# A change to a kernel

A Trainium2 kernel in raw Bass. Each change is traced through the code before it is run; then its result is given, and at the end why.

## The inputs

From the reference program:

~~~python
D_MODEL = 1024
BATCH = 1
SEQ = 256
DEPTH = 1
N_MIXERS = 3
N_LAYERS_A = len(range(0, DEPTH, N_MIXERS))
N_LAYERS_B = len(range(1, DEPTH, N_MIXERS))
N_LAYERS_C = len(range(2, DEPTH, N_MIXERS))
DEEPNORM_ALPHA = (2.0 * DEPTH) ** 0.25
DEEPNORM_BETA = (8.0 * DEPTH) ** -0.25
LN_EPS = 1e-5
A_HEADS = 8
A_HEAD_DIM = D_MODEL // A_HEADS
MOBA_BLOCK = 256
MOBA_TOPK = 3
MOBA_Q_CHUNK = 16
REL_BUCKETS = 32
REL_MAX_DIST = 128
B_GROUPS = 8
B_WIDTH = 2 * D_MODEL
B_CHUNK = 128
C_HEADS = 4
C_KEY_DIM = D_MODEL // 2
C_VAL_DIM = D_MODEL
C_DK = C_KEY_DIM // C_HEADS
C_DV = C_VAL_DIM // C_HEADS
C_GATE_RANK = 16
C_GATE_NORMALIZER = 16.0
C_CHUNK = 64
C_IN_WIDTH = 2 * C_KEY_DIM + 2 * C_VAL_DIM + C_GATE_RANK
N_EXPERTS = 32
TOP_K = 4
D_EXPERT = D_MODEL
SWIGLU_LIMIT = 7.0
SWIGLU_ALPHA = 1.702
MOE_ROW_BLOCK = 128
MIX_WIDTH = D_MODEL
HGRN_WIDTH = MIX_WIDTH // 2
HGRN_HEADS = 4
HGRN_HEAD_DIM = HGRN_WIDTH // HGRN_HEADS
CONV_WIDTH = MIX_WIDTH - HGRN_WIDTH
CONV_K = 3
def setup_inputs(seed=0):
    out = dict(first_inputs(seed))
    for name, value in second_inputs(seed + 1).items():
        if name != "x":
            out[name + "_2"] = value
    return out
def setup_inputs(seed=0):
    import zlib
    import numpy as np
    out = dict(_drawn_inputs(seed))
    spreads = {}
    factors = {'moe_b_gate_up': 8.0, 'moe_b_down': 7.851, 'hgrn_norm_g_2': 2.713}
    for name, (base, spread) in spreads.items():
        noise = np.random.default_rng([zlib.crc32(name.encode()), seed]).standard_normal(out[name].shape)
        drawn = base * np.exp(spread * noise) if base else spread * noise
        out[name] = __import__('jax').numpy.asarray(drawn.astype(out[name].dtype))
    for name, factor in factors.items():
        out[name] = (out[name] * factor).astype(out[name].dtype)
    return out
~~~

## The kernel

This version passes the check below. Parts that the changes do not touch are left out, as marked.

~~~python
from contextlib import ExitStack
import numpy as np
import concourse.bass as bass
from concourse import mybir
P = 128
T, D = 256, 1024
NT = T // P
KC = D // P
H = 8
N_EXP, TOPK, FE = 32, 4, 1024
CAP = 64
ITEMS = N_EXP + (T * TOPK - N_EXP) // CAP + 1
ICOLS = ITEMS + 1
HG = 4
CB = 4
FF = 2816
FB = FF // P
UPG = FB // 2
LEVELS = (1, 2, 4, 8, 16, 32, 64)
ALPHA = 2.0 ** 0.25
LN_EPS, RMS_EPS = 1e-5, 1e-6
# ... lines 22 to 25 left out
SLOTS = 8
# ... lines 27 to 67 left out
def build(nc, x, rel_bias, a_w_in, a_w_out, ln_g, ln_b, w_router, b_router, w_gu, b_gu, w_down, b_down,
# ... lines 69 to 72 left out
    with ExitStack() as ctx:
        def sb(name, shape, dt=f32):
            return ctx.enter_context(nc.sbuf_tensor(name, shape, dt))
        def sem(name):
            return ctx.enter_context(nc.semaphore(name))
        ring = sb("ring", [P, SLOTS * SLOT])
        cst = sb("cst", [P, CONSTS])
        vrow_a = sb("vrow_a", [P, P])
        vrow_b = sb("vrow_b", [36, P])
        vcol = sb("vcol", [P, 164])
        arena = sb("arena", [P, 18640])
        bank = [ctx.enter_context(nc.psum_tensor(f"bank{b}", [P, 512], f32)) for b in range(8)]
# ... lines 85 to 94 left out
        def slot(s, a):
            return ring[:, s * SLOT:(s + 1) * SLOT].rearrange("p (a b) -> p a b", a=a)
        ident, ones = const("ident"), const("ones")
        roots = [(n, 1) for n in range(6)] + [(6, 2 * HG)] + [(n + 7, 1) for n in range(7, 13)]
        variance, inv_root, newton = at(18560, 24), at(18584, 24), at(18608, 24)
        x_tok = at(0, NT, D)
# ... lines 101 to 111 left out
        rel_tab = at(14912, 512, rows=H)
        bucket_sb = at(15424, 512, rows=32)
        behind_sb = at(15936, 512, rows=H)
        relb_sb = at(16448, H, rows=32)
        stats = at(16460, NT, 2, 6)
        moments = at(16484, NT, 2)
        row_g = at(16512, D)
        row_b = at(17536, D)
        h1 = at(4096, NT, D)
# ... lines 121 to 160 left out
        x2 = at(0, NT, D)
# ... lines 162 to 165 left out
        q2 = at(6160, HG, T)
        lf = at(7184, HG, T)
        k2 = at(8208, HG, T)
        cum = at(9232, HG, T)
        cum2 = at(10256, HG, T)
        v2 = at(11280, NT, 512)
        sg2 = at(12304, NT, 512)
        zl = at(13328, HG, T)
        kl = at(14352, HG, T)
        ql = at(15376, HG, T)
# ... lines 176 to 184 left out
        gb = scratch(2560, CB, T)
        o_tok = at(13328, NT, 512)
        mixT = at(4112, HG, T)
        x3 = at(6160, NT, D)
        aT = at(8208, FB, T)
# ... lines 190 to 192 left out
        ss2 = at(16408, 16)
        sq_sum = at(16424, 16)
        y_out = at(2048, NT, D)
        x_in, const_in, rel_in, vrow_in = sem("x_in"), sem("const_in"), sem("rel_in"), sem("vrow_in")
        attn_w = [sem(f"attn_w{s}") for s in range(SLOTS)]
        moe_w = [sem(f"moe_w{s}") for s in range(6)]
        w2_in = [sem(f"w2_in{s}") for s in range(W2_SLOTS)]
# ... lines 200 to 202 left out
        rel_ps, rel_ready = sem("rel_ps"), sem("rel_ready")
        vcol_ps, vcol_ready = sem("vcol_ps"), sem("vcol_ready")
        xT_ps, xT_act, xT_dve = sem("xT_ps"), sem("xT_act"), sem("xT_dve")
        proj_ps, proj_act, proj_dve = sem("proj_ps"), sem("proj_act"), sem("proj_dve")
# ... lines 207 to 209 left out
        out_ps, h1_ready = sem("out_ps"), sem("h1_ready")
# ... lines 211 to 222 left out
        y_ready, prod_ready, moe_done = sem("y_ready"), sem("prod_ready"), sem("moe_done")
        var_ready, rough_ready = sem("var_ready"), sem("rough_ready")
        x2_ready, xn_ready = sem("x2_ready"), sem("xn_ready")
        hT_ps, hT_act, hT_dve = sem("hT_ps"), sem("hT_act"), sem("hT_dve")
        f_abs, lf_ready, lfm_ready, k_ready = sem("f_abs"), sem("lf_ready"), sem("lfm_ready"), sem("k_ready")
        f_log = sem("f_log")
# ... lines 229 to 235 stand in the diff
                                                     sem("x3_ready"))
        x_sq, up_ps, up_ready, up_sig, a_ready = (sem("x_sq"), sem("up_ps"), sem("up_ready"), sem("up_sig"),
                                                  sem("a_ready"))
        cv_ready = sem("cv_ready")
        down_ps, down_sq, y_done, out_done = sem("down_ps"), sem("down_sq"), sem("y_done"), sem("out_done")
        dve_step, act_step = sem("dve_step"), sem("act_step")
# ... lines 242 to 250 left out
        w2_loads = []
# ... lines 252 to 269 left out
        w2_count, seen = [], [0] * W2_SLOTS
# ... lines 271 to 275 left out
        def _(sp):
            sp.dma_start(x_tok, x.rearrange("(t p) d -> p t d", p=P)).then_inc(x_in, 16)
            sp.dma_start(cst[:, :], consts[:, :]).then_inc(const_in, 16)
            for s in range(6):
                sp.dma_start(slot(s, KC), a_w_in[:, s * 512:(s + 1) * 512].rearrange("(c p) n -> p c n", p=P)
                             ).then_inc(attn_w[s], 16)
            for g in range(2):
                sp.dma_start(slot(6 + g, KC), a_w_out[:, g * 512:(g + 1) * 512].rearrange("(c p) n -> p c n", p=P)
                             ).then_inc(attn_w[6 + g], 16)
            def load_expert(e, wait_slot):
                for s in range(6):
                    wait_slot(s)
                    if s < 4:
                        src = w_gu[bass.ds(e, 1), s * 256:(s + 1) * 256, :].rearrange("o (c p) n -> p (o c) n", p=P)
                        dst = slot(s, 2)
                    else:
                        src = w_down[bass.ds(e, 1), (s - 4) * 512:(s - 3) * 512, :].rearrange(
                            "o (c p) n -> p (o c) n", p=P)
# ... lines 294 to 300 stand in the diff
            n_items = sp.value_load(item_exp[0:1, ICOLS:ICOLS + 1], min_val=1, max_val=ITEMS)
            with sp.Fori(1, ITEMS) as i:
                with sp.If(i < n_items):
                    e = sp.value_load(item_exp[0:1, bass.ds(i, 1)], min_val=0, max_val=N_EXP - 1)
                    load_expert(e, lambda s: sp.wait_ge(w_used[s], i))
            def wait_used(n):
# ... lines 307 to 313 stand in the diff
            for n, (s, parts) in enumerate(w2_loads):
                if n == 0:
                    continue
                if n >= W2_SLOTS:
                    wait_used(n - W2_SLOTS)
                for dst, src in parts:
                    sp.dma_start(dst, src).then_inc(w2_in[s], 16)
            for t in range(NT):
                sp.wait_ge(y_done, t + 1)
                sp.dma_start(out[t * P:(t + 1) * P, :], y_out[:, t, :]).then_inc(out_done, 16)
            sp.wait_ge(out_done, 16 * NT)
        @block.gpsimd
        def _(pool):
            pool.dma_start(bucket_sb, buckets[:, :]).then_inc(rel_in, 16)
            pool.dma_start(behind_sb, behind[:, :]).then_inc(rel_in, 16)
            pool.dma_start(relb_sb, rel_bias[:, :]).then_inc(rel_in, 16)
            fc = ffn_conv.rearrange("j (f p) -> (j f) p", p=P)
            pool.dma_start(vrow_a[:, :], fc[0:P, :]).then_inc(vrow_in, 16)
            pool.dma_start(vrow_b[0:4, :], fc[P:132, :]).then_inc(vrow_in, 16)
            for start, rows, src in ((4, 8, pre_mix_g), (12, 8, pre_ffn_g)):
                pool.dma_start(vrow_b[start:start + rows, :], src.rearrange("(c p) -> c p", p=P)).then_inc(vrow_in, 16)
            pool.dma_start(vrow_b[20:32, :], conv_w.rearrange("j (c p) -> (j c) p", p=P)).then_inc(vrow_in, 16)
            pool.dma_start(vrow_b[32:36, :], hgrn_g.rearrange("(c p) -> c p", p=P)).then_inc(vrow_in, 16)
            pool.dma_start(row_g, row(ln_g[0, :], D)).then_inc(ln0_in, 16)
            pool.dma_start(row_b, row(ln_b[0, :], D)).then_inc(ln0_in, 16)
            pool.wait_ge(rel_ready, 1)
            pool.dma_start(rel_rows[:, :], rel_tab).then_inc(rel_stored, 16)
            pool.wait_ge(rel_stored, 16)
            rel_t = rel_rows.tensor
            pool.dma_start(bias[:, :, 0:P], bass.AP(rel_t, P, [[1, P], [2 * T, H], [1, P]])).then_inc(bias_in, 16)
            pool.dma_start(bias[:, :, P:3 * P], bass.AP(rel_t, 0, [[1, P], [2 * T, H], [1, 2 * P]])
                           ).then_inc(bias_in, 16)
            pool.wait_ge(prob_ready, H)
            pool.wait_ge(pt_ps, H)
# ... lines 348 to 350 left out
                pool.dma_start(bgu[q * 32:(q + 1) * 32, :], b_gu[:, q * 512:(q + 1) * 512]).then_inc(moe_small_in, 16)
            pool.dma_start(bdown, b_down[:, :]).then_inc(moe_small_in, 16)
            pool.wait_ge(h1_ready, NT)
            pool.dma_start(row_g, row(ln_g[1, :], D)).then_inc(ln1_in, 16)
            pool.dma_start(row_b, row(ln_b[1, :], D)).then_inc(ln1_in, 16)
            pool.dma_start(lev, levels[:, :, :]).then_inc(lev_in, 16)
# ... lines 357 to 376 stand in the diff
                    b = 2 * t + g
# ... lines 378 to 386 stand in the diff
                g, half = divmod(r, 2)
# ... lines 388 to 397 stand in the diff
                if g < 4:
                    for j in range(2):
                        col = (2 * half + j) * P
                        for c in range(KC):
                            last = mm(bank[b][:, j * T:(j + 1) * T], w[:, c, col:col + P], xT[:, c, :],
                                      start=c == 0, stop=c == KC - 1)
                else:
                    for c in range(KC):
                        last = mm(bank[b][:, :], xT[:, c, half * P:(half + 1) * P], w[:, c, :],
                                  start=c == 0, stop=c == KC - 1)
# ... lines 408 to 416 left out
            def turn_probs(h):
# ... lines 418 to 421 left out
                for j in range(3):
                    last = turn(b[:, j * P:(j + 1) * P], p[:, j * P:(j + 1) * P])
                last.then_inc(pt_ps, 1)
            def values(h):
                pe.wait_ge(pt_ready, h + 1)
                if h >= 2:
                    pe.wait_ge(o_ready, h - 1)
                b, p = bank[4 + h % 2], probT[:, h % 2, :]
                mm(b[:, 0:T], v_tok[:, 0, h * P:(h + 1) * P], p[:, 0:T], start=True, stop=True)
                mm(b[:, P:T], v_tok[:, 1, h * P:(h + 1) * P], p[:, T:3 * P], start=False, stop=True,
                   skip_group_check=True).then_inc(o_ps, 1)
# ... lines 433 to 438 stand in the diff
                turn_probs(h)
                if h + 2 < H:
# ... lines 441 to 449 stand in the diff
                    last.then_inc(out_ps, 1)
            for t in range(NT):
                pe.wait_ge(h1_ready, t + 1)
                for g in range(2):
                    b = 4 + 2 * t + g
                    for j in range(4):
                        last = turn(bank[b][:, j * P:(j + 1) * P], h1[:, t, (4 * g + j) * P:(4 * g + j + 1) * P])
# ... lines 457 to 504 left out
            with pe.Fori(0, ITEMS) as i:
                with pe.If(i < n_items):
# ... lines 507 to 510 left out
                    for q in range(4):
                        half = q % 2
                        mm(bank[q // 2][half * 64:half * 64 + 64, :], bias_sel[:, q, :], bgu, start=True, stop=False)
                    for c in range(KC):
# ... lines 515 to 517 left out
                        for q in range(4):
                            half = q % 2
# ... lines 520 to 536 left out
                    for c in range(KC):
                        if c % 4 == 0:
                            pe.wait_ge(moe_w[4 + c // 4], i * 16 + 16)
                        lhs = actT[:, c % 4, (c // 4) * 64:(c // 4) * 64 + 64]
# ... lines 541 to 553 left out
            pe.drain().then_inc(moe_done, 1)
            def turn_tokens(src, ready, ps):
                for t in range(NT):
                    pe.wait_ge(*ready(t))
                for b in range(4):
                    for j in range(2):
                        for t in range(NT):
                            last = turn(bank[b][:, j * T + t * P:j * T + (t + 1) * P],
                                        src[:, t, (2 * b + j) * P:(2 * b + j + 1) * P])
                    last.then_inc(ps, 1)
            def w2_wait(n):
                pe.wait_ge(w2_in[w2_loads[n][0]], w2_count[n])
                return slot(w2_loads[n][0], KC)
            def channels(w, dst, col):
                for c in range(KC):
                    last = mm(dst, w[:, c, col:col + P], hT[:, c, :], start=c == 0, stop=c == KC - 1)
                return last
# ... lines 571 to 588 stand in the diff
                    else:
# ... lines 590 to 601 stand in the diff
                for b in range(2):
                    for j in range(4):
                        h, t = 2 * b + j // 2, j % 2
# ... lines 605 to 611 stand in the diff
            last.then_inc(lv_ps, 1)
            pe.wait_ge(lv_ready, len(LEVELS) + 2)
            pe.wait_ge(gb_ready, 2)
            pe.wait_ge(v_ready, 2)
            for h in range(HG):
                mm(bank[0][:, h * P:(h + 1) * P], att[:, 2 * h, :], v2[:, 0, h * P:(h + 1) * P], start=True, stop=True)
                mm(bank[1][:, h * P:(h + 1) * P], att[:, 2 * h + 1, :], v2[:, 1, h * P:(h + 1) * P],
                   start=True, stop=False)
# ... lines 620 to 642 stand in the diff
            pe.wait_ge(hT_dve, 8)
            for g in range(UPG):
                w = w2_wait(9 + g)
                for j in range(2):
                    f = 2 * g + j
                    if f >= 2:
                        pe.wait_ge(up_ready, f - 1)
# ... lines 650 to 667 stand in the diff
            copy = nc.scalar.copy
            activate = nc.scalar.activation
            def rough_root(n):
                c, k = roots[n]
                act.wait_ge(var_ready, n + 1)
                link(activate(inv_root[:, c:c + k], variance[:, c:c + k], ACT.Ln))
                activate(inv_root[:, c:c + k], inv_root[:, c:c + k], ACT.Exp, scale=-0.5).then_inc(rough_ready, 1)
# ... lines 675 to 678 left out
            for r in range(0, 12, 2):
                act.wait_ge(proj_ps, r + 1)
                src = bank[(4 + r) % 8][:, :]
                if r < 8:
                    dst, h = (qT, r) if r < 4 else (kT, r - 4)
                    scale = float(P) ** -0.5 if r < 4 else 1.0
                    activate(dst[:, 2 * h:2 * h + 2, :], src.rearrange("p (c n) -> p c n", c=2), ACT.Copy,
                             scale=scale).then_inc(proj_act, 1)
                else:
                    copy(v_tok[:, 0, (r - 8) // 2 * 512:((r - 8) // 2 + 1) * 512], src).then_inc(proj_act, 1)
# ... lines 689 to 724 left out
            with act.Fori(0, ITEMS) as i:
                with act.If(i < n_items):
                    act.wait_ge(hg_ready, i + 1)
                    activate(sig, hg, ACT.Sigmoid, scale=SWI_ALPHA).then_inc(sig_ready, 1)
# ... lines 729 to 740 left out
            for t in range(NT):
                act.wait_ge(x2_ready, t + 1)
                activate(unused(t * D, D), x2[:, t, :], ACT.Square, accum_out=ss[:, t:t + 1]).then_inc(x_sq, 1)
            rough_root(4)
            rough_root(5)
            for b in (0, 2):
                act.wait_ge(hT_ps, b + 1)
                for j in range(2):
                    c = 2 * b + j
                    activate(hT[:, c, :], bank[b][:, j * T:(j + 1) * T], ACT.Copy,
                             scale=vcol[:, 132 + c:133 + c]).then_inc(hT_act, 1)
            for b in range(2):
                act.wait_ge(hT_ps, 4 + b + 1)
                z = zl[:, 2 * b:2 * b + 2, :].rearrange("p c n -> p (c n)")
                activate(z, bank[b][:, :], ACT.Abs).then_inc(f_abs, 1)
                act.wait_ge(f_abs, b + 1)
                link(activate(z, z, ACT.Exp, scale=-1.0))
                activate(z, z, ACT.Ln, bias=1.0).then_inc(f_log, 1)
            for b in range(2):
                act.wait_ge(lfm_ready, b + 1)
                z = k2[:, 2 * b:2 * b + 2, :]
                activate(z, z, ACT.Exp).then_inc(k_ready, 1)
            for b in range(2):
                act.wait_ge(hT_ps, 6 + b + 1)
                activate(kl[:, 2 * b:2 * b + 2, :].rearrange("p c n -> p (c n)"), bank[2 + b][:, :], ACT.Sigmoid
                         ).then_inc(q_sig, 1)
            for t in range(NT):
                act.wait_ge(hT_ps, 8 + t + 1)
                copy(v2[:, t, :], bank[4 + t][:, :]).then_inc(v_ready, 1)
            for t in range(NT):
                act.wait_ge(hT_ps, 10 + t + 1)
# ... lines 772 to 779 stand in the diff
                    copy(dst[:, 2 * b:2 * b + 2, :].rearrange("p c n -> p (c n)"), bank[banks + b][:, :]
                         ).then_inc(done, 1)
# ... lines 782 to 789 stand in the diff
                for h in range(HG):
                    last = activate(unused((t * HG + h) * P, P), bank[t][:, h * P:(h + 1) * P], ACT.Square,
                                    accum_out=ss[:, 2 + t * HG + h:3 + t * HG + h])
            last.then_inc(o2_sq, 1)
            rough_root(6)
            for g in range(2):
# ... lines 796 to 802 stand in the diff
                    if n % count == 0:
# ... lines 804 to 811 stand in the diff
                act.wait_ge(x3_ready, t + 1)
                activate(unused(t * D, D), x3[:, t, :], ACT.Square, accum_out=ss2[:, 4 + t:5 + t]).then_inc(x_sq, 1)
            rough_root(9)
            rough_root(10)
            for b in (0, 2):
                act.wait_ge(hT_ps, 18 + b + 1)
                for j in range(2):
                    c = 2 * b + j
                    activate(hT[:, c, :], bank[b][:, j * T:(j + 1) * T], ACT.Copy,
                             scale=vcol[:, 140 + c:141 + c]).then_inc(hT_act, 1)
            def sigmoid_gate(f):
                act.wait_ge(cv_ready, f + 1)
                activate(sgt[:, f % 2, :], cv[:, f % 2, 0:T], ACT.Sigmoid).then_inc(up_sig, 1)
            for f in range(FB):
                act.wait_ge(up_ps, f + 1)
                if f >= 2:
                    act.wait_ge(a_ready, f - 1)
# ... lines 829 to 833 left out
            sigmoid_gate(FB - 1)
            act.wait_ge(down_ps, 1)
            squares_of((down_ps, lambda n: n // 2 + 1), 2, (0, 1, 2, 3), down_sq)
            rough_root(11)
            rough_root(12)
        @block.vector
# ... lines 840 to 854 stand in the diff
                    dst, h = (qT, r) if r < 4 else (kT, r - 4)
                    scale = float(P) ** -0.5 if r < 4 else 1.0
                    ts(dst[:, 2 * h:2 * h + 2, :], src.rearrange("p (c n) -> p c n", c=2), scale, None, ALU.mult
                       ).then_inc(proj_dve, 1)
                else:
                    dve.tensor_copy(v_tok[:, 1, (r - 9) // 2 * 512:((r - 9) // 2 + 1) * 512], src
                                    ).then_inc(proj_dve, 1)
# ... lines 862 to 867 left out
            def normalise(h):
                dve.wait_ge(exp_ready, h + 1)
                p = prob[:, h % 2, :]
                link(dve.reciprocal(prob_inv[:, h, :], prob_sum[:, h, :]))
                ts(p[:, 0:P], p[:, 0:P], prob_inv[:, h, 0:1], None, ALU.mult)
                ts(p[:, P:3 * P], p[:, P:3 * P], prob_inv[:, h, 1:2], None, ALU.mult).then_inc(prob_ready, 1)
            row_max(0)
            for h in range(H):
# ... lines 876 to 908 stand in the diff
                                bank[b][:, :].rearrange("p (c n) -> p c n", c=4)).then_inc(h1T_dve, 1)
            dve.wait_ge(logit_ps, 1)
            for t in range(NT):
                last = tt(logit[:, t, :], bank[0][:, t * N_EXP:(t + 1) * N_EXP], br, ALU.add)
            link(last)
# ... lines 914 to 916 left out
            ts(gate_s, top8[:, :, 0], -1.0, None, ALU.mult).then_inc(top_ready, 1)
# ... lines 918 to 949 left out
            tt(blocks, blocks, const("first", N_EXP), ALU.max).then_inc(blocks_ready, 1)
# ... lines 951 to 955 left out
            stt(owner, const("item"), span[:, 1:2], from_first, ALU.is_lt, ALU.mult).then_inc(owner_ready, 1)
# ... lines 957 to 974 left out
            with dve.Fori(0, ITEMS) as i:
                with dve.If(i < n_items):
# ... lines 977 to 979 left out
                    for t in range(NT):
                        last = ts(selg[:, t, :], places, item_place[:, t, bass.ds(i, 1)],
# ... lines 982 to 984 left out
                    ts(hg, bank[0][:, :], SWI_LIMIT, None, ALU.min).then_inc(hg_ready, 1)
                    ts(hu, bank[1][:, :], SWI_LIMIT, -SWI_LIMIT, ALU.min, ALU.max).then_inc(gu_read, 1)
                    select_bias(i + 1)
                    dve.wait_ge(gu_read, i + 2)
                    stt(hu, hu, 1.0, hg, ALU.add, ALU.mult).then_inc(prod_ready, 1)
                    dve.wait_ge(prod_ready, i + 1)
                    dve.wait_ge(sig_ready, i + 1)
# ... lines 992 to 1003 stand in the diff
                ts(xn[:, t, :], x2[:, t, :], r, None, ALU.mult).then_inc(xn_ready, 1)
            for b in (1, 3):
                dve.wait_ge(hT_ps, b + 1)
                for j in range(2):
                    c = 2 * b + j
                    ts(hT[:, c, :], bank[b][:, j * T:(j + 1) * T], vcol[:, 132 + c:133 + c], None, ALU.mult
                       ).then_inc(hT_dve, 1)
            marks = ql.rearrange("p h t -> p (h t)")
            link(dve.memset(marks, 1.0))
            link(dve.memset(marks[:, 0:HG * T:64], 0.0))
            link(dve.memset(att, 0.0))
            for b in range(2):
                dve.wait_ge(f_log, b + 1)
                cols = slice(2 * b, 2 * b + 2)
                dst = lf[:, cols, :].rearrange("p c n -> p (c n)")
                link(stt(dst, bank[b][:, :], 0.0, zl[:, cols, :].rearrange("p c n -> p (c n)"),
                         ALU.min, ALU.subtract))
                tt(k2[:, cols, :].rearrange("p c n -> p (c n)"), dst, bank[b][:, :], ALU.subtract
                   ).then_inc(lfm_ready, 1)
            flat = lf.rearrange("p h t -> p (h t)")
# ... lines 1024 to 1035 stand in the diff
                cols = slice(2 * b, 2 * b + 2)
                stt(q2[:, cols, :].rearrange("p c n -> p (c n)"), bank[2 + b][:, :], float(P) ** -0.5,
                    kl[:, cols, :].rearrange("p c n -> p (c n)"), ALU.mult, ALU.mult).then_inc(q_ready, 1)
            for t in range(NT):
                dve.wait_ge(g_sig, t + 1)
                tt(sg2[:, t, :], sg2[:, t, :], bank[6 + t][:, :], ALU.mult).then_inc(g_ready, 1)
            dve.wait_ge(q_ready, 2)
            dve.wait_ge(lev_in, 16)
            def keep(n):
                for b in range(2):
                    dve.wait_ge(lv_ps, 2 * n + b + 1)
                    mask = lev[:, n:n + 1, :].to_broadcast([P, 4, P]).bitcast(u32)
# ... lines 1048 to 1072 stand in the diff
            dve.wait_ge(gc_ready, 2)
            for b in range(2):
                dve.wait_ge(hT_ps, 16 + b + 1)
                cols = slice(2 * b, 2 * b + 2)
                link(tt(cm[:, cols, 2:T + 2], gc[:, cols, :], bank[4 + b][:, :].rearrange("p (c n) -> p c n", c=2),
                        ALU.mult))
            dve.wait_ge(lv_ps, 2 * n + 3)
            dve.tensor_copy(att2.rearrange("p h n -> p (h n)"), bank[2][:, :]).then_inc(lv_ready, 1)
            dve.wait_ge(gb_ready, 2)
            for j in range(3):
                for c in range(CB):
# ... lines 1084 to 1089 left out
            for c in range(CB):
                tt(gb[:, c, :], gb[:, c, :], gc[:, c, :], ALU.mult).then_inc(conv_ready, 1)
            dve.wait_ge(o2_sq, 1)
            dve.wait_ge(g_ready, 2)
            r = root(6, ss[:, 2:10], 1.0 / P, RMS_EPS)
            for t in range(NT):
                for h in range(HG):
                    cols = slice(h * P, (h + 1) * P)
# ... lines 1098 to 1100 left out
            def rms_residual(n, t, sums, banks, gain, base, dst, ready):
                link(tt(sq_sum[:, t:t + 1], sums[0], sums[1], ALU.add))
                r = root(n, sq_sum[:, t:t + 1], 1.0 / D, RMS_EPS)
                for g in range(2):
                    cols = slice(g * 512, (g + 1) * 512)
                    last = stt(dst[:, t, cols], bank[banks[g]][:, :], r, gain[:, cols],
                               ALU.mult, ALU.mult)
                link(last)
                tt(dst[:, t, :], dst[:, t, :], base[:, t, :], ALU.add).then_inc(ready, 1)
# ... lines 1110 to 1116 stand in the diff
                r = root(9 + t, ss2[:, 4 + t:5 + t], 1.0 / D, RMS_EPS)
                ts(xn[:, t, :], x3[:, t, :], r, None, ALU.mult).then_inc(xn_ready, 1)
            for b in (1, 3):
                dve.wait_ge(hT_ps, 18 + b + 1)
                for j in range(2):
                    c = 2 * b + j
                    ts(hT[:, c, :], bank[b][:, j * T:(j + 1) * T], vcol[:, 140 + c:141 + c], None, ALU.mult
# ... lines 1124 to 1127 left out
            for f in range(FB):
# ... lines 1129 to 1145 left out
                tt(aT[:, f, :], y[:, 1, :], sgt[:, f % 2, :], ALU.mult).then_inc(a_ready, 1)
# ... lines 1147 to 1173 left out
~~~

## The check

Each version is built for the chip and then run in the instruction-level simulator with its race detector on. The run must end, and the outputs must be finite and agree with the reference within bounds. A version can fail by a data race, a semaphore race, a deadlock, NaN or inf, wrong values, a read of memory that it has not written, or a refusal by the build. The simulator fills memory that was never written with NaN and refuses most reads of bytes that still belong to an earlier tile. The race detector takes semaphore waits and drains, with what follows from them, as order. Queue order serves between TensorE's matmuls and transposes, except in the row-tile case below; on another engine it does not order a compute instruction's write after an earlier compute instruction's read, whatever the distance. It also counts as data races, when nothing orders them, two engines on one PSUM bank and 32-partition quadrant, reads included; two matmuls from different row tiles of one tiling mode into one bank and quadrant; and two Pool instructions in which different Q7 cores both read or both write the same 16 partitions, the cores being counted from each operand's start partition. A wait on an engine's compute instruction covers its earlier compute instructions. Most reads of SBUF or PSUM bytes last written under another tensor's name are refused, padding included.

## Change 1, to the kernel above

~~~diff
--- before.py
+++ after.py
@@ -229,7 +229,7 @@
         q_sig, q_ready, g_sig, g_ready, v_ready = (sem("q_sig"), sem("q_ready"), sem("g_sig"), sem("g_ready"),
                                                    sem("v_ready"))
         gb_ready, gc_ready, ch_read, conv_ready = sem("gb_ready"), sem("gc_ready"), sem("ch_read"), sem("conv_ready")
-        dec_ready, z_ready, kl_ready, ql_ready = sem("dec_ready"), sem("z_ready"), sem("kl_ready"), sem("ql_ready")
+        dec_ready, z_ready, ql_ready = sem("dec_ready"), sem("z_ready"), sem("ql_ready")
         lv_ps, lv_ready, o2_ps, o2_sq, o2_ready = (sem("lv_ps"), sem("lv_ready"), sem("o2_ps"), sem("o2_sq"),
                                                    sem("o2_ready"))
         mT_ps, mT_ready, mix_ps, mix_sq, x3_ready = (sem("mT_ps"), sem("mT_ready"), sem("mix_ps"), sem("mix_sq"),
@@ -294,7 +294,7 @@
                         dst = slot(s, 4)
                     sp.dma_start(dst, src).then_inc(moe_w[s], 16)
             load_expert(0, lambda s: sp.wait_ge(proj_ps, 2 * (s + 1)))
-            sp.wait_ge(out_ps, 2)
+            sp.wait_ge(out_ps, 3)
             for dst, src in w2_loads[0][1]:
                 sp.dma_start(dst, src).then_inc(w2_in[W2_FIRST], 16)
             sp.wait_ge(items_ready, 1)
@@ -307,7 +307,7 @@
                 if n < 7:
                     sp.wait_ge(hT_ps, 4 + 2 * (n + 1))
                 elif n < 9:
-                    sp.wait_ge(mix_ps, 2 * (n - 7 + 1))
+                    sp.wait_ge(mix_ps, n - 4)
                 else:
                     sp.wait_ge(up_ps, 2 * (n - 9 + 1))
             sp.wait_ge(moe_done, 1)
@@ -357,20 +357,12 @@
             pool.wait_ge(x2_ready, NT)
             pool.dma_start(row_g, row(post_mix_g, D)).then_inc(post_in, 16)
             pool.dma_start(row_b, row(post_ffn_g, D)).then_inc(post_in, 16)
-            pool.wait_ge(k_ready, 2)
-            pool.wait_ge(q_ready, 2)
-            for n in range(len(LEVELS)):
-                pool.wait_ge(z_ready, n + 1)
-                pool.wait_ge(lv_ps, 2 * (n + 1))
-                pool.tensor_tensor(kl, k2, zl, ALU.mult).then_inc(kl_ready, 1)
         @block.tensor
         def _(pe):
             mm = pe.matmul
             def turn(dst, src, rows=P):
                 return pe.transpose(dst, src, ident[0:rows, 0:rows])
             pe.wait_ge(const_in, 16)
-            pe.wait_ge(rel_in, 48)
-            mm(bank[7][0:H, :], relb_sb, bucket_sb, start=True, stop=True).then_inc(rel_ps, 1)
             pe.wait_ge(x_in, 16)
             for t in range(NT):
                 for g in range(2):
@@ -378,9 +370,6 @@
                     for j in range(4):
                         last = turn(bank[b][:, j * P:(j + 1) * P], x_tok[:, t, (4 * g + j) * P:(4 * g + j + 1) * P])
                     last.then_inc(xT_ps, 1)
-            pe.wait_ge(vrow_in, 96)
-            turn(bank[6][:, 0:P], vrow_a[:, :])
-            turn(bank[6][:, P:P + 36], vrow_b[:, :], 36).then_inc(vcol_ps, 1)
             pe.wait_ge(xT_act, 2)
             pe.wait_ge(xT_dve, 2)
             for r in range(12):
@@ -388,10 +377,14 @@
                 b = (4 + r) % 8
                 if half == 0:
                     pe.wait_ge(attn_w[g], 16)
-                if r == 2:
-                    pe.wait_ge(vcol_ready, 1)
-                if r == 3:
-                    pe.wait_ge(rel_ready, 1)
+                if r == 9:
+                    pe.wait_ge(rel_in, 48)
+                    pe.wait_ge(proj_act, 3)
+                    mm(bank[0][0:H, :], relb_sb, bucket_sb, start=True, stop=True).then_inc(rel_ps, 1)
+                    pe.wait_ge(vrow_in, 96)
+                    pe.wait_ge(proj_dve, 3)
+                    turn(bank[1][:, 0:P], vrow_a[:, :])
+                    turn(bank[1][:, P:P + 36], vrow_b[:, :], 36).then_inc(vcol_ps, 1)
                 if r >= 8:
                     pe.wait_ge(proj_dve if r % 2 else proj_act, (r - 8) // 2 + 1)
                 w = slot(g, KC)
@@ -433,6 +426,7 @@
             pe.wait_ge(proj_act, 6)
             pe.wait_ge(proj_dve, 6)
             pe.wait_ge(bias_in, 32)
+            pe.wait_ge(vcol_ready, 1)
             scores(0)
             scores(1)
             for h in range(H):
@@ -441,9 +435,9 @@
                     scores(h + 2)
                 values(h)
             pe.wait_ge(o_ready, H)
-            for g in range(2):
-                pe.wait_ge(attn_w[6 + g], 16)
-                for t in range(NT):
+            for t in range(NT):
+                for g in range(2):
+                    pe.wait_ge(attn_w[6 + g], 16)
                     for h in range(H):
                         last = mm(bank[2 * g + t][:, :], oT[:, h, t * P:(t + 1) * P], slot(6 + g, KC)[:, h, :],
                                   start=h == 0, stop=h == H - 1)
@@ -571,18 +565,11 @@
             turn_tokens(xn, lambda t: (xn_ready, t + 1), hT_ps)
             pe.wait_ge(hT_act, 4)
             pe.wait_ge(hT_dve, 4)
-            for n in range(7):
+            for n in range(4):
                 w = w2_wait(n)
-                if n == 4:
-                    pe.wait_ge(lfm_ready, 2)
-                if n == 5:
-                    pe.wait_ge(q_ready, 2)
-                if n == 6:
-                    pe.wait_ge(v_ready, 2)
-                first = (0, 2, 4, 6, 0, 2, 4)[n]
                 for half in range(2):
-                    b = bank[first + half]
-                    if n in (2, 3):
+                    b = bank[2 * n + half]
+                    if n >= 2:
                         for c in range(KC):
                             last = mm(b[:, :], hT[:, c, half * P:(half + 1) * P], w[:, c, :],
                                       start=c == 0, stop=c == KC - 1)
@@ -590,12 +577,12 @@
                         for j in range(2):
                             last = channels(w, b[:, j * T:(j + 1) * T], (2 * half + j) * P)
                     last.then_inc(hT_ps, 1)
-            pe.wait_ge(k_ready, 2)
-            pe.wait_ge(q_ready, 2)
-            pe.wait_ge(g_ready, 2)
-            for n in range(1 + len(LEVELS)):
-                if n:
-                    pe.wait_ge(kl_ready, n)
+            def level(n):
+                if n == 0:
+                    pe.wait_ge(k_ready, 2)
+                    pe.wait_ge(q_ready, 2)
+                    pe.wait_ge(g_ready, 2)
+                else:
                     pe.wait_ge(ql_ready, n)
                     pe.wait_ge(lv_ready, n)
                 ks, qs = (k2, q2) if n == 0 else (kl, ql)
@@ -605,7 +592,20 @@
                         last = mm(bank[6 + b][:, j * P:(j + 1) * P], ks[:, h, t * P:(t + 1) * P],
                                   qs[:, h, t * P:(t + 1) * P], start=True, stop=True)
                     last.then_inc(lv_ps, 1)
-            pe.wait_ge(ql_ready, len(LEVELS) + 2)
+            done = 0
+            for n in range(4, 7):
+                w = w2_wait(n)
+                pe.wait_ge(*((lfm_ready, 2), (q_ready, 2), (v_ready, 2))[n - 4])
+                for half in range(2):
+                    for j in range(2):
+                        last = channels(w, bank[2 * (n - 4) + half][:, j * T:(j + 1) * T], (2 * half + j) * P)
+                        if j == 1:
+                            last.then_inc(hT_ps, 1)
+                        if 4 * (n - 4) + 2 * half + j >= 3 and done <= len(LEVELS):
+                            level(done)
+                            done += 1
+            assert done == 1 + len(LEVELS)
+            pe.wait_ge(ql_ready, len(LEVELS) + 1)
             pe.wait_ge(gc_ready, 2)
             for h in range(HG):
                 last = mm(bank[2][:, h * P:(h + 1) * P], kl[:, h, 0:P], ql[:, h, P:T], start=True, stop=True)
@@ -620,23 +620,29 @@
                 last = mm(bank[1][:, h * P:(h + 1) * P], att2[:, h, :], v2[:, 0, h * P:(h + 1) * P],
                           start=False, stop=True)
             last.then_inc(o2_ps, 1)
+            def mix(t, g, chunks):
+                w = slot(w2_loads[7 + g][0], KC)
+                for c in chunks:
+                    lhs = mixT[:, c, t * P:(t + 1) * P] if c < HG else gb[:, c - HG, t * P:(t + 1) * P]
+                    last = mm(bank[2 + 2 * t + g][:, :], lhs, w[:, c, :], start=c == HG, stop=c == HG - 1)
+                return last
+            pe.wait_ge(conv_ready, CB)
+            for g in range(2):
+                w2_wait(7 + g)
+                for t in range(NT):
+                    mix(t, g, range(HG, KC))
             pe.wait_ge(o2_ready, 1)
             for g in range(2):
                 for j in range(2):
                     for t in range(NT):
                         h = 2 * g + j
-                        last = turn(bank[(3, 6)[g]][:, j * T + t * P:j * T + (t + 1) * P],
+                        last = turn(bank[6 + g][:, j * T + t * P:j * T + (t + 1) * P],
                                     o_tok[:, t, h * P:(h + 1) * P])
                 last.then_inc(mT_ps, 1)
             pe.wait_ge(mT_ready, 4)
-            pe.wait_ge(conv_ready, CB)
-            for g in range(2):
-                w = w2_wait(7 + g)
-                for t in range(NT):
-                    for c in range(KC):
-                        lhs = mixT[:, c, t * P:(t + 1) * P] if c < HG else gb[:, c - HG, t * P:(t + 1) * P]
-                        last = mm(bank[2 * g + t][:, :], lhs, w[:, c, :], start=c == 0, stop=c == KC - 1)
-                    last.then_inc(mix_ps, 1)
+            for t in range(NT):
+                for g in range(2):
+                    mix(t, g, range(HG)).then_inc(mix_ps, 1)
             pe.wait_ge(x3_ready, NT)
             turn_tokens(xn, lambda t: (xn_ready, NT + t + 1), hT_ps)
             pe.wait_ge(hT_act, 8)
@@ -650,18 +656,25 @@
                     b = bank[4 + f % 2]
                     channels(w, b[:, 0:T], j * P)
                     channels(w, b[:, T:2 * T], 256 + j * P).then_inc(up_ps, 1)
-            for c in range(FB):
+            def down(c, t):
+                w = slot(w2_loads[9 + UPG + c // 4][0], 4)
+                for g in range(2):
+                    last = mm(bank[2 * t + g][:, :], aT[:, c, t * P:(t + 1) * P],
+                              w[:, c % 4, g * 512:(g + 1) * 512], start=c == 0, stop=c == FB - 1)
+                return last
+            tail = FB - 4
+            for c in range(tail):
                 if c % 4 == 0:
-                    n = 9 + UPG + c // 4
-                    pe.wait_ge(w2_in[w2_loads[n][0]], w2_count[n])
-                    w = slot(w2_loads[n][0], 4)
+                    w2_wait(9 + UPG + c // 4)
                 pe.wait_ge(a_ready, c + 1)
                 for t in range(NT):
-                    for g in range(2):
-                        last = mm(bank[2 * t + g][:, :], aT[:, c, t * P:(t + 1) * P],
-                                  w[:, c % 4, g * 512:(g + 1) * 512], start=c == 0, stop=c == FB - 1)
-                        if c == FB - 1 and g == 1:
-                            last.then_inc(down_ps, 1)
+                    down(c, t)
+            w2_wait(9 + UPG + FB // 4)
+            pe.wait_ge(a_ready, FB)
+            for t in range(NT):
+                for c in range(tail, FB):
+                    last = down(c, t)
+                last.then_inc(down_ps, 1)
         @block.scalar
         def _(act):
             link = Link(act, act_step)
@@ -772,8 +785,7 @@
                 activate(sg2[:, t, :], bank[6 + t][:, :], ACT.Sigmoid).then_inc(g_sig, 1)
             def decay(n):
                 act.wait_ge(dec_ready, n + 1)
-                link(activate(zl, zl, ACT.Abs))
-                activate(zl, zl, ACT.Exp, scale=-1.0).then_inc(z_ready, 1)
+                activate(zl, zl, ACT.Exp).then_inc(z_ready, 1)
             def take(ps, banks, dst, done):
                 for b in range(2):
                     act.wait_ge(hT_ps, ps + b + 1)
@@ -782,8 +794,9 @@
             decay(0)
             take(12, 0, gb, gb_ready)
             decay(1)
+            decay(2)
             take(14, 2, gc, gc_ready)
-            for n in range(2, len(LEVELS) + 1):
+            for n in range(3, len(LEVELS) + 1):
                 decay(n)
             act.wait_ge(o2_ps, 1)
             for t in range(NT):
@@ -796,7 +809,7 @@
                 act.wait_ge(mT_ps, g + 1)
                 for j in range(2):
                     h = 2 * g + j
-                    activate(mixT[:, h, :], bank[(3, 6)[g]][:, j * T:(j + 1) * T], ACT.Copy,
+                    activate(mixT[:, h, :], bank[6 + g][:, j * T:(j + 1) * T], ACT.Copy,
                              scale=vcol[:, 160 + h:161 + h]).then_inc(mT_ready, 1)
             def squares_of(ps, count, banks, done):
                 for n, b in enumerate(banks):
@@ -804,8 +817,7 @@
                         act.wait_ge(ps[0], ps[1](n))
                     last = activate(unused(n * 512, 512), bank[b][:, :], ACT.Square, accum_out=ss2[:, n:n + 1])
                     last.then_inc(done, 1)
-            act.wait_ge(mix_ps, 4)
-            squares_of((mix_ps, lambda n: 4), 4, (0, 2, 1, 3), mix_sq)
+            squares_of((mix_ps, lambda n: n + 2), 2, (2, 3, 4, 5), mix_sq)
             rough_root(7)
             rough_root(8)
             for t in range(NT):
@@ -840,15 +852,16 @@
         def _(dve):
             link = Link(dve, dve_step)
             tt, ts, stt = dve.tensor_tensor, dve.tensor_scalar, dve.scalar_tensor_tensor
-            dve.wait_ge(rel_ps, 1)
-            tt(rel_tab, bank[7][0:H, :], behind_sb, ALU.add).then_inc(rel_ready, 1)
             for b in (1, 3):
                 dve.wait_ge(xT_ps, b + 1)
                 dve.tensor_copy(xT[:, 4:8, (b // 2) * P:(b // 2 + 1) * P],
                                 bank[b][:, :].rearrange("p (c n) -> p c n", c=4)).then_inc(xT_dve, 1)
-            dve.wait_ge(vcol_ps, 1)
-            dve.tensor_copy(vcol[:, :], bank[6][:, 0:164]).then_inc(vcol_ready, 1)
             for r in range(1, 12, 2):
+                if r == 9:
+                    dve.wait_ge(rel_ps, 1)
+                    tt(rel_tab, bank[0][0:H, :], behind_sb, ALU.add).then_inc(rel_ready, 1)
+                    dve.wait_ge(vcol_ps, 1)
+                    dve.tensor_copy(vcol[:, :], bank[1][:, 0:164]).then_inc(vcol_ready, 1)
                 dve.wait_ge(proj_ps, r + 1)
                 src = bank[(4 + r) % 8][:, :]
                 if r < 8:
@@ -876,33 +889,43 @@
                 if h + 1 < H:
                     row_max(h + 1)
                 normalise(h)
-            def root(n, src, scale, eps):
+            def root_of(n, src, scale, eps):
+                c, k = roots[n]
+                ts(variance[:, c:c + k], src, scale, eps, ALU.mult, ALU.add).then_inc(var_ready, 1)
+            def refine(n):
                 c, k = roots[n]
                 v, y, w = (a[:, c:c + k] for a in (variance, inv_root, newton))
-                ts(v, src, scale, eps, ALU.mult, ALU.add).then_inc(var_ready, 1)
                 dve.wait_ge(rough_ready, n + 1)
                 link(tt(w, y, y, ALU.mult))
                 link(tt(w, w, v, ALU.mult))
                 link(ts(w, w, -0.5, 1.5, ALU.mult, ALU.add))
                 link(tt(y, y, w, ALU.mult))
                 return y
-            def layer_norm(z, t, n, ready):
-                for g in range(2):
-                    last = dve.bn_stats(stats[:, t, g, :], z[:, g * 512:(g + 1) * 512])
-                link(last)
-                link(dve.bn_aggr(moments[:, t, :], stats[:, t, :, :].rearrange("p a b -> p (a b)")))
-                r = root(n, moments[:, t, 1:2], 1.0, LN_EPS)
-                link(ts(z, z, moments[:, t, 0:1], r, ALU.subtract, ALU.mult))
-                link(tt(z, z, row_g, ALU.mult))
-                tt(z, z, row_b, ALU.add).then_inc(ready, 1)
+            def root(n, src, scale, eps):
+                root_of(n, src, scale, eps)
+                return refine(n)
+            def layer_norm(z, base, banks, n, done, ready):
+                def moments_of(t):
+                    dve.wait_ge(*done(t))
+                    for g in range(2):
+                        cols = slice(g * 512, (g + 1) * 512)
+                        last = stt(z[:, t, cols], base[:, t, cols], ALPHA, banks[2 * g + t][:, :], ALU.mult, ALU.add)
+                    link(last)
+                    for g in range(2):
+                        last = dve.bn_stats(stats[:, t, g, :], z[:, t, g * 512:(g + 1) * 512])
+                    link(last)
+                    link(dve.bn_aggr(moments[:, t, :], stats[:, t, :, :].rearrange("p a b -> p (a b)")))
+                    root_of(n + t, moments[:, t, 1:2], 1.0, LN_EPS)
+                def scale(t):
+                    r = refine(n + t)
+                    link(stt(z[:, t, :], z[:, t, :], moments[:, t, 0:1], row_g, ALU.subtract, ALU.mult))
+                    stt(z[:, t, :], z[:, t, :], r, row_b, ALU.mult, ALU.add).then_inc(ready, 1)
+                moments_of(0)
+                moments_of(1)
+                scale(0)
+                scale(1)
             dve.wait_ge(ln0_in, 32)
-            dve.wait_ge(out_ps, 4)
-            for t in range(NT):
-                for g in range(2):
-                    cols = slice(g * 512, (g + 1) * 512)
-                    last = stt(h1[:, t, cols], x_tok[:, t, cols], ALPHA, bank[2 * g + t][:, :], ALU.mult, ALU.add)
-                link(last)
-                layer_norm(h1[:, t, :], t, t, h1_ready)
+            layer_norm(h1, x_tok, bank[0:4], 0, lambda t: (out_ps, 2 * t + 2), h1_ready)
             for b in (5, 7):
                 dve.wait_ge(h1T_ps, b - 3)
                 dve.tensor_copy(h1T[:, 4:8, (b // 2 - 2) * P:(b // 2 - 1) * P],
@@ -992,12 +1015,7 @@
                     tt(act_e.rearrange("p c n -> p (c n)"), hu, sig, ALU.mult).then_inc(act_ready, 1)
             dve.wait_ge(moe_done, 1)
             dve.wait_ge(ln1_in, 32)
-            for t in range(NT):
-                for g in range(2):
-                    cols = slice(g * 512, (g + 1) * 512)
-                    last = stt(x2[:, t, cols], h1[:, t, cols], ALPHA, bank[4 + 2 * g + t][:, :], ALU.mult, ALU.add)
-                link(last)
-                layer_norm(x2[:, t, :], t, 2 + t, x2_ready)
+            layer_norm(x2, h1, bank[4:8], 2, lambda t: (moe_done, 1), x2_ready)
             for t in range(NT):
                 dve.wait_ge(x_sq, t + 1)
                 r = root(4 + t, ss[:, t:t + 1], 1.0 / D, RMS_EPS)
@@ -1024,12 +1042,14 @@
             link(dve.tensor_tensor_scan(cum.rearrange("p h t -> p (h t)"), marks, flat, 0.0, ALU.mult, ALU.add))
             link(dve.memset(marks[:, 64:HG * T:128], 1.0))
             link(dve.tensor_tensor_scan(cum2.rearrange("p h t -> p (h t)"), marks, flat, 0.0, ALU.mult, ALU.add))
+            def squares(buffer, n):
+                return buffer.rearrange("p h t -> p (h t)").rearrange("p (a b) -> p a b", b=2 * LEVELS[n])
             def decays(n):
+                src, dst = squares(cum if LEVELS[n] < 64 else cum2, n), squares(zl, n)
                 m = LEVELS[n]
-                src = (cum if m < 64 else cum2).rearrange("p h t -> p (h t)").rearrange("p (a b) -> p a b", b=2 * m)
-                mid = src[:, :, m - 1:m].to_broadcast([P, HG * T // (2 * m), 2 * m])
-                dst = zl.rearrange("p h t -> p (h t)").rearrange("p (a b) -> p a b", b=2 * m)
-                tt(dst, src, mid, ALU.subtract).then_inc(dec_ready, 1)
+                mid = src[:, :, m - 1:m].to_broadcast([P, HG * T // (2 * m), m])
+                tt(dst[:, :, 0:m], mid, src[:, :, 0:m], ALU.subtract)
+                tt(dst[:, :, m:2 * m], src[:, :, m:2 * m], mid, ALU.subtract).then_inc(dec_ready, 1)
             decays(0)
             for b in range(2):
                 dve.wait_ge(q_sig, b + 1)
@@ -1048,25 +1068,28 @@
                     last = dve.copy_predicated(att[:, 4 * b:4 * b + 4, :], mask,
                                                bank[6 + b][:, :].rearrange("p (a n) -> p a n", a=4))
                 last.then_inc(lv_ready, 1)
-            def queries(n):
+            def decayed(n):
+                m = LEVELS[n]
                 dve.wait_ge(z_ready, n + 1)
-                tt(ql, q2, zl, ALU.mult).then_inc(ql_ready, 1)
+                tt(squares(kl, n)[:, :, 0:m], squares(k2, n)[:, :, 0:m], squares(zl, n)[:, :, 0:m], ALU.mult)
+                tt(squares(ql, n)[:, :, m:2 * m], squares(q2, n)[:, :, m:2 * m], squares(zl, n)[:, :, m:2 * m],
+                   ALU.mult).then_inc(ql_ready, 1)
+                dve.wait_ge(ql_ready, n + 1)
             for n in range(len(LEVELS)):
-                dve.wait_ge(lv_ps, 2 * n + 2)
-                queries(n)
+                if n:
+                    dve.wait_ge(lv_ps, 2 * n + 2)
+                decayed(n)
+                if n + 1 < len(LEVELS):
+                    decays(n + 1)
+                else:
+                    link(tt(zl[:, :, 0:P], cum2[:, :, P - 1:P].to_broadcast([P, HG, P]), cum2[:, :, 0:P],
+                            ALU.subtract))
+                    dve.tensor_copy(zl[:, :, P:T], cum2[:, :, P:T]).then_inc(dec_ready, 1)
                 keep(n)
-                if n + 1 < len(LEVELS):
-                    dve.wait_ge(kl_ready, n + 1)
-                    dve.wait_ge(ql_ready, n + 1)
-                    decays(n + 1)
             n = len(LEVELS)
-            dve.wait_ge(kl_ready, n)
-            dve.wait_ge(ql_ready, n)
-            link(tt(zl[:, :, 0:P], cum2[:, :, 0:P], cum2[:, :, P - 1:P].to_broadcast([P, HG, P]), ALU.subtract))
-            dve.tensor_copy(zl[:, :, P:T], cum2[:, :, P:T]).then_inc(dec_ready, 1)
             dve.wait_ge(lv_ps, 2 * n + 2)
             dve.wait_ge(z_ready, n + 1)
-            tt(kl[:, :, 0:P], k2[:, :, 0:P], zl[:, :, 0:P], ALU.mult).then_inc(ql_ready, 1)
+            tt(kl[:, :, 0:P], k2[:, :, 0:P], zl[:, :, 0:P], ALU.mult)
             tt(ql[:, :, P:T], q2[:, :, P:T], zl[:, :, P:T], ALU.mult).then_inc(ql_ready, 1)
             keep(n)
             link(dve.memset(cm[:, :, 0:2], 0.0))
@@ -1110,7 +1133,7 @@
             dve.wait_ge(post_in, 32)
             for t in range(NT):
                 dve.wait_ge(mix_sq, 2 * t + 2)
-                rms_residual(7 + t, t, (ss2[:, 2 * t:2 * t + 1], ss2[:, 2 * t + 1:2 * t + 2]), (t, 2 + t), row_g, x2, x3,
+                rms_residual(7 + t, t, (ss2[:, 2 * t:2 * t + 1], ss2[:, 2 * t + 1:2 * t + 2]), (2 + 2 * t, 3 + 2 * t), row_g, x2, x3,
                              x3_ready)
             for t in range(NT):
                 dve.wait_ge(x_sq, NT + t + 1)
~~~

### Trace

1. Hunks in order.
 - `kl_ready` goes.
 - SP waits `out_ps` 3 instead of 2; reuse after loads 7 and 8 waits `mix_ps` n-4.
 - Pool loses its seven `kl` products.
 - PE moves the `rel` matmul from bank 7 to bank 0, and the `vrow` turns from bank 6 to bank 1, both to r == 9; `vcol_ready` is awaited before `scores(0)`.
 - The output projection becomes t-outer.
 - Loads 4 to 6 interleave with `level(n)`.
 - The mixer sum goes to banks 2 to 5 in two parts; o_tok turns go to banks 6 and 7.
 - The last four down chunks become t-outer.
 - ACT drops Abs, moves `decay(2)` forward and renumbers banks.
 - DVE splits `root`, rewrites `layer_norm`, signs the decays, and writes half of `kl` and `ql` per level.

2. Banks at r == 9. Projection r writes bank (4+r)%8, so bank 0 holds r=4 and bank 1 holds r=5. ACT reads r = 0, 2, 4, so `pe.wait_ge(proj_act, 3)` covers bank 0; DVE reads 1, 3, 5, so `proj_dve` 3 covers bank 1. DVE at r == 9 waits `rel_ps` only after r=7, and PE asks no more than r=5 from it: no cycle. DVE then reads `bank[0]`, then `bank[1]`, and increments `vcol_ready`; PE waits for that before scores.

3. Waits lost there: `rel_ready` and `vcol_ready` at r=2 and 3 guarded banks 6 and 7, which these operations no longer use. `behind_sb` reaches DVE through PE's `rel_in` 48 and `rel_ps`. Later ACT reads of `vcol` follow `hT_ps`, hence PE's `vcol_ready`. Could projection outputs now overwrite `bucket_sb`, which lives longer? The addresses of qT, kT and v_tok are left out. The printed rel buffers begin at 14912, and nothing printed places a projection there.

4. Output projection. `out_ps` runs (t0,g0)=1, (t0,g1)=2, (t1,g0)=3, (t1,g1)=4. The old wait of 2 meant that g=0, slot 6, was finished; that point is now 3, as SP says. `layer_norm` waits 2t+2: at t=0 DVE reads banks 0 and 2 while PE writes 1 and 3. Different banks do not collide.
 h1 at t=0 is now written while PE still reads oT for t=1. oT's address is left out, so an overlap with 4096 cannot be shown.

5. `layer_norm`. `moments_of(0)` and `moments_of(1)` raise `var_ready` in order, and ACT's roots 0, 1 and 2, 3 take separate columns. `refine` waits `rough_ready` n+1, which also orders the variance write. Two stt give (z-mean)*g, then times r plus b. The first is linked before the second, and `r` was linked in `refine`. The scalars are [P,1] operands, all in SBUF. Pool's overwrite of row_g waits `h1_ready` NT, raised by the final instruction for each t, so earlier row_g reads are covered.

6. Interleaving. Index 4(n-4)+2·half+j is at least 3 at 3..11, nine places for eight levels: level 0 at 3, level 4 at 7, level 7 at 10, and the assert holds. `hT_ps` still counts 4+8+6=18, with 14 after load 4. Banks: load 4 on 0, 1 after `lfm_ready` 2; load 5 on 2, 3 after `q_ready` 2; load 6 on 4, 5 after `v_ready` 2. Levels use 6, 7 after `g_ready` 2, the last reader there.

7. Does the interleave deadlock?
 - ACT's `take(12...)` needs `hT_ps` 14, raised at index 3 before level 0; level 0 needs only k, q and g.
 - Level 1 (index 4) needs `ql_ready` 1, from `decay(0)`.
 - Level 2 (index 5) needs z 2, from `decay(1)`.
 - Level 3 (index 6) needs z 3, from `decay(2)`, placed before `take(14...)`; its `dec_ready` 3 follows `lv_ps` 4, from level 1.
 - Level 4 (index 7) needs z 4, which follows `take(14...)` and so `hT_ps` 16; that increment sits on the matmul before level 4.
 - Level 7 needs z 7, and nothing waits on `hT_ps` 17 or 18 before it.
 The circle never closes.

8. Level buffers. For n >= 1 DVE waits `lv_ps` 2n+2, so level n has finished reading the previous kl and ql. At n=0 level 0 reads k2 and q2. The q products' read of kl is behind `q_ready` 2, and the mask reads of ql are linked scans. `dve.wait_ge(ql_ready, n + 1)` ends `decayed`, covering both products, before `decays(n+1)` overwrites zl; ACT's zl write is covered by `z_ready`. At the tail `ql_ready` reaches 7+1=8, matching PE's `len(LEVELS) + 1`.

9. Half-written buffers: is anything unwritten or infinite read? kl was filled by the sigmoid and ql by `memset(marks, 1.0)`, whole and under the same arena. Stale halves are finite. `copy_predicated` keeps only masked pairs, queries in the second half with keys in the first, though the mask's own construction is not printed. Decay signs: cum falls, so mid-src over the first half and src-mid over the second are at most 0, equal to -|cum-mid|. For m=1 the slices have width one. The tail gives cum2[P-1]-cum2 and cum2[P:T], also nonpositive.

10. Mixer. Before the first part PE has `lv_ready` 9 (DVE's reads of banks 4, 5 and 2 done) and `gc_ready` 2 (banks 2, 3 taken). `conv_ready` CB covers gb, and DVE reaches it without waiting on o2. Chunk 4 starts the group, 5..7 add, then 0..2 add and 3 stops. The turns between go to banks 6 and 7, so no flag clears banks 2 to 5; by the Trainium skill's PSUM page a start clears only its own bank. Banks 6 and 7 were released by `keep(7)`.

11. `mix_ps` 2 gives banks 2, 3 and 4 gives 4, 5, matching `lambda n: n + 2` and the residual's `(2 + 2 * t, 3 + 2 * t)`. Load 7's last use is `mix_ps` 3 and load 8's is 4, matching n-4. The up projection reuses banks 4, 5 only after `x3_ready` NT.

12. Down: FB=22, tail=18. c=16 waits for load 24, which also holds 18 and 19; FB//4=5 gives load 25 for 20 and 21. `a_ready` 22 is met by f=21. Each bank starts at c=0 and stops at 21; `down_ps` 1 means t=0 complete while PE moves to banks 2, 3.

13. Forecast: no fault is found. The riskiest access is the rewrite of kl and ql while PE levels interleave with projections; `dve.wait_ge(lv_ps, 2 * n + 2)` together with `pe.wait_ge(ql_ready, n)` closes it. The unprinted oT address is the remaining doubt. The change should pass.

Verdict before the run: it passes the check (chance of passing: 83 in 100).

### Result

The version passed the check.

## Why change 1 passed

A near version deadlocked:

~~~text
DeadlockException: Deadlock detected!
simulate(): machine quiescent with 23 timeline(s) still parked — deadlock:
  core 0 I-169: parked on SemWait { wait: SyncWait { sync_type: semaphore, id: 191, ant_name: Some("hT_ps"), wait_mode: sem_ge_imm, wait_value: Some(16), wait_reg: None }, receive_overhead_ns: 0 }
  core 0 I-1876: parked on SemWait { wait: SyncWait { sync_type: semaphore, id: 191, ant_name: Some("hT_ps"), wait_mode: sem_ge_imm, wait_value: Some(16), wait_reg: None }, receive_overhead_ns: 8 }
[cut]
~~~

From that version to this one:

~~~diff
--- before.py
+++ after.py
@@ -795,6 +795,7 @@
             take(12, 0, gb, gb_ready)
             decay(1)
+            decay(2)
             take(14, 2, gc, gc_ready)
-            for n in range(2, len(LEVELS) + 1):
+            for n in range(3, len(LEVELS) + 1):
                 decay(n)
             act.wait_ge(o2_ps, 1)
~~~

The tightest place is the ring of PE, ACT and DVE waits inside the interleaved loop. `hT_ps` is 12 before load 4. Load 5's second half raises it to 16 at index 4+2+1 = 7, so level 3, at index 6, comes earlier on PE's queue. Level 3 waits `pe.wait_ge(ql_ready, n)` for 3. DVE gives that in `decayed(2)`, after `dve.wait_ge(z_ready, n + 1)` for 3, which only `decay(2)` on ACT supplies.

In the near version `decay(2)` stood after `take(14, 2, gc, gc_ready)`, whose second wait is `hT_ps` 16. PE could not issue that matmul until level 3 had its queries, so the ring closed. The message shows waits on `hT_ps` with `wait_value: Some(16)`; it names no engine, so one of them is likely ACT's.

Here `decay(2)` precedes that take. It needs `dec_ready` 3, which DVE issues after `lv_ps` 4 from level 1, at index 4. Level 3 then proceeds, index 7 raises 16, and level 4 needs `z_ready` 4, which may follow the take. The deciding rule comes from the code: each engine's waits stand in its own program order, and the ring must stay open.

The trace in hindsight. The forecast was right. Step 7 decided it: its chain from level 3 through z 3 to `decay(2)`, "placed before `take(14...)`", is the one the near version breaks. Recounts agree: indices 3 to 11, `hT_ps` 4+8+6 = 18, `ql_ready` 8, `lv_ready` 9, and loads 24 and 25.

Steps 3 and 4 rested on left-out addresses of projections and oT, step 4 also on the unprinted `W2_FIRST`, and step 9 on the unprinted masks. The pass settles these for the simulator only; behaviour on a chip was not run.

To carry over. When projections and dependent levels are interleaved on one engine, check for each level which other engine must act first, and whether that engine stands behind a wait for a projection issued later than the level.
